# A change to a kernel

A Trainium2 kernel in Tile. Each change is traced through the code before it is run; then its result is given, and at the end why.

## The inputs

From the reference program:

~~~python
D_MODEL = 1024
BATCH = 1
SEQ = 512
DEPTH = 1
CHUNK = 64
N_MEM = 256
EPS = 1e-6
NEG_INF = -1e30
N_NORMS = 6
BRANCH_DIM = D_MODEL // 2
N_BRANCH = 3
HEAD_DIM = 64
A_Q_HEADS = BRANCH_DIM // HEAD_DIM
A_KV_HEADS = 2
A_GROUP = A_Q_HEADS // A_KV_HEADS
A_Q_DIM = A_Q_HEADS * HEAD_DIM
A_KV_DIM = A_KV_HEADS * HEAD_DIM
WINDOW = 128
WINDOW_CHUNKS = WINDOW // CHUNK
ATT_BLOCK = 128
SGU_CHUNK = 128
SGU_GROUPS = 4
SGU_DIM = BRANCH_DIM
SGU_GROUP_DIM = SGU_DIM // SGU_GROUPS
POOL_WINDOWS = (2, 4, 8, 16)
POOL_GROUPS = 4
POOL_DIM = BRANCH_DIM
POOL_GROUP_DIM = POOL_DIM // POOL_GROUPS
IN_SIZES = (A_Q_DIM, A_KV_DIM, A_KV_DIM, SGU_DIM, SGU_DIM, POOL_DIM, N_BRANCH * D_MODEL)
IN_DIM = A_Q_DIM + 2 * A_KV_DIM + 2 * SGU_DIM + POOL_DIM + N_BRANCH * D_MODEL
MEM_HEADS = 4
MEM_HEAD_DIM = 128
MEM_DIM = MEM_HEADS * MEM_HEAD_DIM
D_FF = 4 * D_MODEL
MLA_HEADS = 8
MLA_Q_RANK = 384
MLA_KV_RANK = 256
MLA_NOPE_DIM = 64
MLA_ROPE_DIM = 32
MLA_V_DIM = 64
FOX_HEADS = 8
def setup_inputs(seed=0):
    out = dict(first_inputs(seed))
    for name, value in second_inputs(seed + 1).items():
        if name != "x":
            out[name + "_2"] = value
    return out
def setup_inputs(seed=0):
    import zlib
    import numpy as np
    out = dict(_drawn_inputs(seed))
    spreads = {}
    factors = {'attn_sinks': 8.0,
     'b_ada_2': 8.0,
     'norm1_g_2': 8.0,
     'mla_qa_g_2': 8.0,
     'mla_kva_g_2': 8.0,
     'w_uq_2': 4.902,
     'mla_q_g_2': 8.0,
     'mla_k_g_2': 8.0,
     'fox_q_g_2': 8.0,
     'fox_k_g_2': 8.0,
     'b_f_2': 4.184,
     'norm2_g_2': 8.0}
    for name, (base, spread) in spreads.items():
        noise = np.random.default_rng([zlib.crc32(name.encode()), seed]).standard_normal(out[name].shape)
        drawn = base * np.exp(spread * noise) if base else spread * noise
        out[name] = __import__('jax').numpy.asarray(drawn.astype(out[name].dtype))
    for name, factor in factors.items():
        out[name] = (out[name] * factor).astype(out[name].dtype)
    return out
~~~

## The kernel

This version passes the check below. Parts that the changes do not touch are left out, as marked.

~~~python
import math
from contextlib import ExitStack
import numpy as np
import concourse.bass as bass
import concourse.tile as tile
from concourse import mybir
from concourse._compat import with_exitstack
import concourse._compat as _compat
def _warn_once_fixed(msg, *args, **kwargs):
    kwargs.pop("level", None)
    pass
_compat.warn_once_per_call_stack = _warn_once_fixed
_compat.log.warn_once_per_call_stack = _warn_once_fixed
try:
    import concourse.bass as _b
    _b.log.warn_once_per_call_stack = _warn_once_fixed
except Exception:
    pass
FT = mybir.dt.float32
FR = mybir.dt.float32r
BF = mybir.dt.bfloat16
F16 = mybir.dt.float16
I32 = mybir.dt.int32
U32 = mybir.dt.uint32
AF = mybir.ActivationFunctionType
OP = mybir.AluOpType
AX = mybir.AxisListType
PSUM = bass.MemoryType.PSUM
DRAM = bass.MemoryType.DRAM
S = 512
D = 1024
KT = 8
EPS = 1e-6
NEG = -1e30
P_LAYOUT = [
# ... lines 36 to 44 left out
P_N = _n
C_LAYOUT = [
# ... lines 47 to 54 left out
C_N = _n
# ... lines 56 to 58 left out
    def put(name, a):
        a = np.asarray(a, f)
        c[:, C_COL[name]:C_COL[name] + a.shape[1]] = a
# ... lines 62 to 80 left out
def pack_fm(w, tiles):
    k = w.shape[0] // 128
    cols = np.concatenate(tiles)
    a = w[:, cols].reshape(k, 128, len(tiles), 128)
    return np.ascontiguousarray(a.transpose(2, 1, 0, 3))
def rng_tiles(lo, hi):
    return [np.arange(i, i + 128) for i in range(lo, hi, 128)]
def col(v):
    return np.asarray(v).reshape(-1, 128).T
def lay_out(i):
    f = np.float32
    a = {}
    fm = lambda t: np.ascontiguousarray(t.reshape(t.shape[0], KT, 128).transpose(2, 1, 0))
    a["xT"] = fm(i["x"][0])
    a["memT"] = fm(i["mem"][0])
    w = i["w_in"][0]
    tiles = [np.concatenate([np.arange(j * 64, j * 64 + 64), np.arange((4 + j) * 64, (4 + j) * 64 + 64)]) for j in range(4)]
# ... lines 98 to 144 left out
    def put(name, b):
        b = np.asarray(b)
        b = b.reshape(128, -1)
        p[:, P_COL[name]:P_COL[name] + b.shape[1]] = b
# ... lines 149 to 161 left out
    gq, gk = i["mla_q_g_2"], i["mla_k_g_2"]
    z = lambda n: np.zeros(n, f)
    o = lambda n: np.ones(n, f)
    sw = lambda g: np.concatenate([g[80:96], g[64:80]])
    put("qa_e", np.concatenate([gq[:64], gq[64:], z(32)]))
    put("qb_e", np.concatenate([z(96), sw(gq)]))
# ... lines 168 to 177 left out
def tile_kernel(ctx, tc, I, out):
    nc = tc.nc
    V, A, G, T = nc.vector, nc.scalar, nc.gpsimd, nc.tensor
    per = ctx.enter_context(tc.tile_pool(name="per", bufs=1))
    dram = ctx.enter_context(tc.tile_pool(name="dram", bufs=1, space=DRAM))
    class Pools:
        pass
    pl = Pools()
    def open_psum(**bufs):
        st = ExitStack()
        pl.psum = st.enter_context(tc.tile_pool(name="psum", bufs=1, space=PSUM, reuse_waits="tile"))
        pl.banks = bufs
        return st
    def ps(name, tag, shape=(128, 512)):
        return pl.psum.tile(list(shape), FT, name=name, tag=tag, bufs=pl.banks[tag])
    x = per.tile([128, KT, S], FT, name="x")
    prm = per.tile([128, P_N], FT, name="prm")
    cst = per.tile([128, C_N], FT, name="cst")
    nc.sync.dma_start(x[:, 0], I["xT"][:, 0])
    nc.sync.dma_start(prm, I["params"])
    def P(name, j=0, n=1):
        return prm[:, P_COL[name] + j:P_COL[name] + j + n]
    def C(name, j=0, n=1):
        return cst[:, C_COL[name] + j:C_COL[name] + j + n]
    ident = C("ident", 0, 128)
    one = C("one")
    def g(name, dt=FT, shape=(128, 512)):
        return pl.g.tile(list(shape), dt, name=name, tag="g")
    def small(name, n, dt=FT):
        if n <= 8:
            return pl.sm.tile([128, n], dt, name=name, tag="s", bufs=40)
        return pl.sm.tile([128, n], dt, name=name, tag="sb", bufs=6)
    def split(h, l, src, scale=None, eng=None):
        if scale is None:
            A.activation(h, src, AF.Copy)
            (eng or V).tensor_tensor(l, src, h.bitcast(FT), op=OP.subtract)
        else:
            A.activation(h, src, AF.Copy, scale=scale)
            V.scalar_tensor_tensor(l, src, scale, h.bitcast(FT), op0=OP.mult, op1=OP.subtract)
    fillers = []
    pl.fill = .34
    count = [0]
    def fetch(ap, n=1024, eng=None, later_=None):
        r = pl.w.tile([128, 1024], FT, name="wr", tag="wr", bufs=pl.nr)
        nc.sync.dma_start(r[:, :n], ap)
        h = pl.w.tile([128, 1024], FR, name="wh", tag="wh", bufs=pl.nh)
        l = pl.w.tile([128, 1024], FR, name="wl", tag="wl", bufs=pl.nh)
        if later_ is None:
            split(h[:, :n], l[:, :n], r[:, :n], eng=eng)
        else:
            A.activation(h[:, :n], r[:, :n], AF.Copy)
            later_.append(lambda: V.tensor_tensor(l[:, :n], r[:, :n], h[:, :n].bitcast(FT), op=OP.subtract))
        count[0] += pl.fill
        if fillers and count[0] > .999:
            count[0] -= 1
            fillers.pop(0)()
        return h[:, :n], l[:, :n]
    events, clock = [], [0]
    def tick():
        clock[0] += 1
        while events and events[0][0] <= clock[0]:
            events.pop(0)[1]()
    def at_times(times, steps):
        events.extend([(clock[0] + after, f) for after, f in zip(times, steps)])
        events.sort(key=lambda e: e[0])
    def settle(done=None, c=None):
        while events and (done is None or c.start not in done):
            events.pop(0)[1]()
    def mm3(o, pairs, first=True, last=True):
        n = len(pairs)
        for j, ((wh, wl), (xh, xl)) in enumerate(pairs):
            T.matmul(o, wh, xh, start=first and j == 0, stop=False)
            T.matmul(o, wh, xl, start=False, stop=False)
            T.matmul(o, wl, xh, start=False, stop=last and j == n - 1)
            tick()
    def linear(w, X, tag="mm"):
        h, l = w if isinstance(w, tuple) else fetch(w, len(X) * 128)
        h = h.rearrange("p (k c) -> p k c", c=128)
        l = l.rearrange("p (k c) -> p k c", c=128)
        o = ps("acc", tag)
        mm3(o, [((h[:, j], l[:, j]), X[j]) for j in range(len(X))])
        return o
    def linear2(w, X):
        k = len(X)
        h, l = w if isinstance(w, tuple) else fetch(w, 2 * k * 128)
        h = h.rearrange("p (m k c) -> p m k c", m=2, k=k)
        l = l.rearrange("p (m k c) -> p m k c", m=2, k=k)
        for a in range(2):
            o = ps("acc", "mm")
            mm3(o, [((h[:, a, j], l[:, a, j]), X[j]) for j in range(k)])
            yield o
    def ss_cols(o, sq, rhs):
        for t in range(sq.shape[-1] // 128):
            T.matmul(o[:, t], sq[:, t * 128:(t + 1) * 128], rhs, start=True, stop=True)
    def rsqrt_mean(dst, src, n, inv):
        v = small("vv", n)
        V.tensor_scalar(v, src, inv, EPS, op0=OP.mult, op1=OP.add)
        G.tensor_tensor(dst, v, mhalf[:, :n], op=OP.pow)
    def turned(o, src, rows=0):
        T.transpose(o, src, ident[rows:, rows:])
    def ss_turned(dst, o, sq, w):
        for t in range(sq.shape[-1] // 128):
            turned(o[:, t * 128:(t + 1) * 128], sq[:, t * 128:(t + 1) * 128])
        V.tensor_reduce(dst, o[:, :sq.shape[-1]].rearrange("p (c n) -> p c n", n=w), axis=AX.X, op=OP.add)
    def bcast(r, name, tag="tp", nt=4):
        o = ps(name, tag)
        for t in range(nt):
            turned(o[:, t * 128:(t + 1) * 128], r[:, t:t + 1].to_broadcast([128, 128]))
        return o
    def token_rstd(sq, dim, nt=4, name="rs", tag="tp"):
        o = ps(name + "_p", tag)
        r = small(name, nt)
        if nt == 4:
            v = small("rs_", nt)
            ss_turned(v, o, sq, 128)
        else:
            v = o[:, :nt]
            ov = o[:, :nt].rearrange("p (t c) -> p t c", c=1)
            ss_cols(ov, sq, one)
        rsqrt_mean(r, v, nt, 1.0 / dim)
        return r
    class SumSq:
        def __init__(self, width=512, tag="sq"):
            self.acc, self.width, self.tag = None, width, tag
        def add(self, src):
            if self.width == 256:
                q = pl.bd.tile([128, 256], FT, name="sq", tag=self.tag, bufs=3)
            else:
                q = g("sq")
            A.activation(q, src, AF.Square)
            if self.acc is None:
                self.acc = q
            else:
                G.tensor_tensor(self.acc, self.acc, q, op=OP.add)
    st1 = ExitStack()
    pl.sm = st1.enter_context(tc.tile_pool(name="small", bufs=1))
    pl.w = st1.enter_context(tc.tile_pool(name="weights", bufs=1))
    pl.nr, pl.nh = 3, 4
    stg1 = ExitStack()
    pl.bd = stg1.enter_context(tc.tile_pool(name="boundary", bufs=1))
    pl.g = stg1.enter_context(tc.tile_pool(name="generic", bufs=32))
    sta = ExitStack()
    adp = sta.enter_context(tc.tile_pool(name="ada", bufs=1))
    st_ps = open_psum(mm=4, sc=2, tp=2)
    ada = {}
    def ada_unit(c, k):
        def run():
            r = pl.w.tile([128, 1024], FT, name="wr", tag="wr", bufs=pl.nr)
            nc.sync.dma_start(r, I["w_ada"][k * 128:(k + 1) * 128, c * 1024:(c + 1) * 1024])
            if k == 0:
                ada[c] = adp.tile([128, 1024], FT, name="adaacc", tag="adaacc", bufs=1)
# ... lines 329 to 337 left out
    ALL = slice(0, 512)
    pl.tag2 = "tp"
    HALVES = (slice(0, 256), slice(256, 512))
    def run(rests):
        f = rests.pop(0)
        if f:
            f()
    class Gained:
        def __init__(self, j0):
            self.j0, self.X, self.R, self.ss, self.done = j0, [], None, {}, set()
        def take(self, k, c=ALL):
# ... lines 349 to 351 left out
            gain = P("g_norm", self.j0 + k)
            A.activation(h[:, c], x[:, k, c], AF.Copy, scale=gain)
            if k == 0:
                self.ss[c.start] = SumSq(c.stop - c.start, "sq2")
# ... lines 356 to 358 left out
            def rest():
                V.scalar_tensor_tensor(l[:, c], x[:, k, c], gain, h[:, c].bitcast(FT), op0=OP.mult, op1=OP.subtract)
            return rest
        def sums(self, c=ALL):
            self.r = token_rstd(self.ss[c.start].acc, D, nt=(c.stop - c.start) // 128, name="nr", tag=pl.tag2)
        def finish(self, c=ALL):
            n = (c.stop - c.start) // 128
            rp = bcast(self.r, "nrb", nt=n, tag=pl.tag2)
            if self.R is None:
                self.R = g("R")
            V.tensor_copy(self.R[:, c], rp[:, :n * 128])
            return self.R
    class Collect:
        def __init__(self, j0, c=ALL):
            self.j0, self.c, self.n = j0, c, c.stop - c.start
            self.ys, self.ss = {}, SumSq(self.n)
        def take(self, m, o, keep):
            self.ss.add(o)
            A.activation(keep, o, AF.Copy, scale=P("g_norm", self.j0 + m))
            self.ys[m] = keep
        def sums(self):
            self.r = token_rstd(self.ss.acc, D, nt=self.n // 128, name="pr")
        def finish(self, then):
            rp = bcast(self.r, "prb", nt=self.n // 128)[:, :self.n]
            rests = []
            for k in range(KT):
                t = g("pt_")[:, :self.n]
                V.tensor_tensor(t, self.ys[k], rp, op=OP.mult)
                V.tensor_tensor(x[:, k, self.c], x[:, k, self.c], t, op=OP.add)
                rests.append(then(k, self.c))
                if len(rests) > (self.n == 256):
                    run(rests)
            while rests:
                run(rests)
    def there_and_back(w, first=()):
        held = list(first)
        for m in range(KT):
            if m >= len(held):
                held.append(fetch(w[m]))
            yield HALVES[0], m, held[m]
        for m in range(KT - 1, -1, -1):
            yield HALVES[1], m, held[m] if m >= KT - 4 else fetch(w[m])
    def part(X, c):
        return [(h[:, c], l[:, c]) for h, l in X]
    def norms(times, y, n, c):
        def start(f, *a):
            return lambda: f(*a)
        steps = [start(n.sums, c), start(n.finish, c)]
        if y is not None:
            steps = [y.sums, start(y.finish, n.take)] + steps
        at_times(times, steps)
    def linears_halved(ws_, n):
        os_ = [ps("acc", "mm" if i < 4 else "sc") for i in range(len(ws_))]
        for c in HALVES:
            settle(n.done, c)
            for w, o in zip(ws_, os_):
                parts = [[p.rearrange("p (k c) -> p k c", c=128) for p in hl]
                         for hl in ([w] if isinstance(w, tuple) else w)]
                nk = KT // len(parts)
                mm3(o[:, c], [((parts[j // nk][0][:, j % nk], parts[j // nk][1][:, j % nk]), p)
                              for j, p in enumerate(part(n.X, c))])
        return os_
# ... lines 421 to 427 left out
    n0 = Gained(0)
    for k in range(KT):
        n0.take(k)()
    X = n0.X
    identr = per.tile([128, 128], FR, name="identr")
    V.tensor_copy(identr, ident)
    identb = per.tile([128, 128], BF, name="identb")
    V.tensor_copy(identb, ident)
    maskw = per.tile([128, 256], BF, name="maskw")
    G.memset(maskw, 0.0)
    G.memset(maskw[0:64, 192:256], NEG)
    G.memset(maskw[64:128, 0:64], NEG)
    maskc = per.tile([128, 128], BF, name="maskc")
    io = per.tile([128, 128], FT, name="io")
    G.iota(io, pattern=[[1, 128]], base=0, channel_multiplier=-1, allow_small_or_imprecise_dtypes=True)
    V.tensor_scalar(maskc, io, 0.0, NEG, op0=OP.is_gt, op1=OP.mult)
    mhalf = per.tile([128, 64], FT, name="mhalf")
    G.memset(mhalf, -0.5)
    mod = per.tile([128, 48], FT, name="mod")
    silc = per.tile([128, 8], FT, name="silc")
    first_p = [linear(w, X) for w in w_first[:1]]
    n0.sums()
    R = n0.finish()
    first_p += [linear(w, X) for w in w_first[1:]]
    st2 = ExitStack()
    br = st2.enter_context(tc.tile_pool(name="branches", bufs=1))
    def proj_in(m):
        return linear(I["w_in"][m], X)
    def branch_tiles():
        h = br.tile([128, 4, 512], FR, name="bh", tag="bh", bufs=2)
        l = br.tile([128, 4, 512], FR, name="bl", tag="bl", bufs=2)
        return h, l
# ... lines 460 to 467 left out
    def gelu_in(o):
        z = g("suz")
        V.tensor_tensor(z, o, R, op=OP.mult)
        A.activation(z, z, AF.Gelu_apprx_tanh)
        return z
# ... lines 473 to 481 left out
        A.activation(z, o, AF.Square, accum_out=ss)
        r = small("rsv", 1)
        rsqrt_mean(r, ss, 1, 1.0 / 512)
        V.scalar_tensor_tensor(z, o, r, gs, op0=OP.mult, op1=OP.mult)
        vn.append(z)
    yh, yl = branch[1] = branch_tiles()
    for c in range(4):
# ... lines 489 to 492 left out
        V.tensor_tensor(z.rearrange("p (n i) -> p n i", n=4), o.rearrange("p (n i) -> p n i", n=4),
                        bs[:, c:c + 1].to_broadcast([128, 4, 128]), op=OP.add)
        V.tensor_tensor(z, z, u[c], op=OP.mult)
        split(yh[:, c], yl[:, c], z)
    A.activation(silc, P("c", 0, 8), AF.Tanh, scale=0.5)
    V.scalar_tensor_tensor(silc, silc, 1.0, P("c", 0, 8), op0=OP.add, op1=OP.mult)
    V.tensor_scalar(silc, silc, 0.5, None, op0=OP.mult)
# ... lines 500 to 503 left out
    for m in range(5):
        o = proj_in(m)
        d = g("qk")
        V.tensor_tensor(d, o, R, op=OP.mult)
        q.append(d)
    kk = q.pop()
    o = proj_in(5)
    vf = g("vf")
    V.tensor_tensor(vf, o, R, op=OP.mult)
# ... lines 513 to 515 left out
    vt = g("vt")
    A.activation(vt, vt_p, AF.Copy)
    yh, yl = branch[0] = branch_tiles()
    soft = {}
    def win_scores(n, kv):
# ... lines 521 to 523 left out
        for pr in range(2):
            s = ps("s", "sc").rearrange("p (a k) -> p a k", a=2)
            for a in range(2):
                j = 2 * pr + a
                T.matmul(s[:, a, c0:], q[j][rows, n * 128:(n + 1) * 128],
                         kk[rows, (n - 1) * 128 + c0:(n + 1) * 128], start=True, stop=False)
                T.matmul(s[:, a, c0:], identb, maskw[:, c0:], start=False, stop=True)
            sk = P("sinks", 4 * kv + 2 * pr, 2)
            mx = small("mx", 2)
# ... lines 533 to 550 left out
    def win_values(n):
        kbs = [1] if n == 0 else [0, 1]
        pts = {}
        for kv in range(2):
            for kb in kbs:
# ... lines 556 to 561 left out
                else:
                    A.activation(pts[kv, kb], pp, AF.Copy)
        o = ps("o", "tp")
        for kb in kbs:
# ... lines 566 to 576 left out
    NG = 8
# ... lines 578 to 580 left out
    def gate(j):
        if j >= len(order):
            return
        n, m = order[j]
        o = proj_in(18 + n * 8 + m)
        t = br.tile([128, 512], FT, name="gate", tag="gate", bufs=NG)
        V.tensor_tensor(t, o, R, op=OP.mult)
        A.activation(t, t, AF.Tanh, scale=0.5)
        gate_of[n, m] = t
# ... lines 590 to 609 left out
    for gi, w in enumerate((2, 4, 8, 16)):
        o = proj_in(14 + gi)
        c = br.tile([128, 528], FT, name="pc", tag="pc", bufs=2)
# ... lines 613 to 616 left out
        while step < w:
            lo += step
            b = br.tile([128, 528], FT, name="pb", tag="pb", bufs=2)
# ... lines 620 to 622 left out
        d = g("pd")
        V.scalar_tensor_tensor(d, a[:, 16:], 1.0 / w, c[:, 16:], op0=OP.mult, op1=OP.subtract)
        f = small("pf", 16)
        V.tensor_tensor(f, a[:, 16:32], C("poolinv", gi * 16, 16), op=OP.mult)
# ... lines 627 to 632 left out
    M = []
# ... lines 634 to 649 left out
    mp_ = st2.enter_context(tc.tile_pool(name="mem", bufs=1, reuse_waits="tile"))
    mem = mp_.tile([128, KT, 256], FT, name="mem")
    nc.sync.dma_start(mem, I["memT"])
    MX = []
    mh = mp_.tile([128, KT, 256], FR, name="mh_")
    ml = mp_.tile([128, KT, 256], FR, name="ml_")
# ... lines 656 to 660 left out
    Rm = mp_.tile([128, 256], FT, name="Rm")
    rms = []
    def mem_norm():
        rms.append(token_rstd(mss.acc, D, nt=2, name="nmr"))
        rm_p = bcast(rms[0], "nmb", nt=2)
        V.tensor_copy(Rm, rm_p[:, :256])
    mk = mp_.tile([128, 4, 256], FT, name="mk")
    mv = mp_.tile([128, 2, 512], FT, name="mv")
    n2 = Gained(16)
    at_times((3, 5, 10, 50, 55), [mem_norm, y1.sums, lambda: y1.finish(n2.take), n2.sums, n2.finish])
    pl.fill = 0
# ... lines 672 to 694 left out
    X = n2.X
    sc_m = 1.0 / math.sqrt(128)
    OM = []
    qms, pms = {}, {}
    def mem_query(hd):
        o = linear(I["w_q_mem"][hd], X)
        qms[hd] = g("qm")
        settle()
        V.tensor_tensor(qms[hd], o, n2.R, op=OP.mult)
    def mem_scores(hd):
        p = pms[hd] = mp_.tile([128, 4, 256], FT, name="pm", tag="pm", bufs=2)
# ... lines 706 to 751 left out
    pl.tag2 = "sc"
# ... lines 753 to 770 left out
    X, R = n4.X, n4.R
    st2.close()
    pl.fill = 0
    st3 = ExitStack()
    tab = st3.enter_context(tc.tile_pool(name="tables", bufs=1, reuse_waits="tile", side="right"))
    st2 = ExitStack()
    ff = st2.enter_context(tc.tile_pool(name="ffn", bufs=1, reuse_waits="tile"))
    yacc = ff.tile([128, KT, 512], FT, name="yacc")
    MAGIC = 12582912.0
# ... lines 780 to 782 left out
        V.tensor_scalar(ang, posf, invf, None, op0=OP.mult)
        kq = g("kq")
        V.tensor_scalar(kq, ang, 1.0 / (2.0 * math.pi), MAGIC, op0=OP.mult, op1=OP.add)
        V.tensor_scalar(kq, kq, MAGIC, None, op0=OP.subtract)
# ... lines 787 to 794 left out
        A.activation(cs, ang, AF.Sin, scale=0.5)
# ... lines 796 to 798 left out
    def table(sn, cs, a, b, sgn, more, name):
        bc = small("bc", 1)
        V.tensor_tensor(bc, b, sgn, op=OP.mult)
        ac = a
        if more is not None:
            ac = small("ac", 1)
            V.tensor_tensor(ac, a, more, op=OP.mult)
        t = tab.tile([128, 512], FT, name=name, tag=name)
        V.tensor_scalar(t, cs, ac, None, op0=OP.mult)
        V.scalar_tensor_tensor(t, sn, bc, t, op0=OP.mult, op1=OP.add)
        tabs[name] = t
    def rotary_tables():
        posi = g("posi", I32)
        nc.sync.dma_start(posi, bass.AP(tensor=I["pos"].tensor, offset=I["pos"].offset, ap=[[0, 128], [1, 512]]))
        posf = g("posf")
        V.tensor_copy(posf, posi)
        sn, cs = trig(posf, C("invf_e"))
        table(sn, cs, P("qa_e"), P("qb_e"), C("sgn_e"), P("ka_e"), "tq_e")
        sn, cs = trig(posf, C("invf_o"))
        table(sn, cs, P("qa_o"), P("qb_o"), C("sgn_o"), P("ka_o"), "tq_o")
        table(sn, cs, P("kpa"), P("kpb"), C("sgn_o"), None, "tk")
    pl.fill = 1
    for gr in range(4):
        U = []
        for m in range(8):
# ... lines 824 to 828 left out
            h = ff.tile([128, 512], FR, name="uh", tag="uh", bufs=10)
            l = ff.tile([128, 512], FR, name="ul", tag="ul", bufs=10)
# ... lines 831 to 845 left out
    class Modulated:
        def __init__(self, gname, sh, scl):
            self.g1 = small("g1", 8)
            self.sh = sh
            V.scalar_tensor_tensor(self.g1, mod[:, scl * 8:scl * 8 + 8], 1.0, P(gname, 0, 8), op0=OP.add, op1=OP.mult)
            self.X, self.ss, self.done = [], {}, set()
        def take(self, k, c=ALL):
            if c.start not in self.ss:
                self.ss[c.start] = SumSq(c.stop - c.start, "sq2")
            self.ss[c.start].add(x[:, k, c])
        def sums(self, c=ALL):
            self.r = token_rstd(self.ss[c.start].acc, D, nt=(c.stop - c.start) // 128, name="mr", tag=pl.tag2)
        def finish(self, c=ALL):
# ... lines 859 to 861 left out
            for k in range(KT):
                if len(self.X) == k:
                    self.X.append(pl.X())
                t = pl.bd.tile([128, 256], FT, name="mt", tag="mt", bufs=3)
# ... lines 866 to 876 left out
    def fetch_u(ap):
        r = pl.w.tile([128, 1024], FT, name="wr", tag="wr", bufs=pl.nr)
        nc.sync.dma_start(r, ap)
        parts = []
        for c in (slice(0, 512), slice(512, 1024)):
            h, l = (ff.tile([128, 512], FR, name=n, tag=n, bufs=10) for n in ("uh", "ul"))
            split(h, l, r[:, c])
            parts.append((h, l))
        return parts
    pl.X = lambda: (g("xh", FR), g("xl", FR))
# ... lines 887 to 903 left out
    X = m1.X
# ... lines 905 to 907 left out
    at = st2.enter_context(tc.tile_pool(name="attn", bufs=1, reuse_waits="tile"))
    x1 = dram.tile([128, KT, S], FT, name="x1")
    nc.sync.dma_start(x1, x)
    fq, fk = [x[:, m] for m in range(4)], [x[:, 4 + m] for m in range(4)]
    rf = at.tile([128, 64], FT, name="rf", tag="rf")
    vfox = at.tile([128, 4, 512], FT, name="vfox")
    sums = []
    def fox_sums():
        m, s = sums.pop(0)
        fp_ = ps("fss", "tp")
        v = small("fss_", 8)
        ss_turned(v, fp_, s, 64)
        rsqrt_mean(rf[:, m * 8:m * 8 + 8], v, 8, 1.0 / 64)
# ... lines 921 to 937 left out
    class LowRank:
        def __init__(self, gname, dim, name):
            self.gname, self.dim, self.name, self.parts, self.ss = gname, dim, name, [], SumSq()
        def take(self, o):
            h, l = g(self.name + "h", FR), g(self.name + "l", FR)
            split(h, l, o, P(self.gname, len(self.parts)))
            self.ss.add(o)
            self.parts.append((h, l))
        def finish(self):
            r = at.tile([128, 4], FT, name=self.name + "r", tag=self.name + "r")
            o = ps("lr_p", "tp")
            v = small("lr_", 4)
            ss_turned(v, o, self.ss.acc, 128)
            rsqrt_mean(r, v, 4, 1.0 / self.dim)
            return r
# ... lines 953 to 957 left out
    CKV, CQ = ckv.parts, cq.parts
# ... lines 959 to 963 left out
    A.activation(sq, o, AF.Square, scale=C("kpe"))
# ... lines 965 to 976 left out
    krot = at.tile([128, 512], FT, name="krot")
# ... lines 978 to 982 left out
    for m in range(4):
        o = ps("acc", "mm")
        mm3(o, [((h[:, m, k], l[:, m, k]), CKV[k]) for k in range(2)])
        zz = at.tile([128, 512], FT, name="kn", tag="kn", bufs=4)
        V.tensor_tensor(zz, o, Rckv, op=OP.mult)
# ... lines 988 to 994 left out
    vmla = at.tile([128, 4, 512], FT, name="vmla")
# ... lines 996 to 1004 left out
    rk = at.tile([128, 32], FT, name="rk", tag="rk")
    rsqrt_mean(rk, ks, 32, 1.0 / 96)
    fc = at.tile([8, 512], FT, name="fc", tag="fc")
    nfc = at.tile([8, 512], FT, name="nfc", tag="nfc")
# ... lines 1009 to 1019 left out
        A.activation(e, e, AF.Exp, scale=-1.0)
        V.tensor_scalar(d, e, 2.0, None, op0=OP.add)
        V.reciprocal(d, d)
        V.tensor_tensor(e, e, d, op=OP.mult)
        V.tensor_tensor(d, e, e, op=OP.mult)
# ... lines 1025 to 1027 left out
        V.scalar_tensor_tensor(pz, pz, 1.0, e, op0=OP.add, op1=OP.mult)
        V.tensor_scalar(z, z, 0.0, None, op0=OP.min)
        V.scalar_tensor_tensor(z, pz, -2.0, z, op0=OP.mult, op1=OP.add)
        return z, tri
    def forget_sums(z, tri):
        cp = ps("fc_p", "tp")
        for t in range(4):
            T.matmul(cp[:8, t * 128:], z[:, t * 8:(t + 1) * 8], tri[:, :512 - t * 128],
                     start=t == 0, stop=t == 3, skip_group_check=True)
        A.activation(fc, cp[:8], AF.Copy)
        A.activation(nfc, cp[:8], AF.Copy, scale=-1.0)
# ... lines 1039 to 1042 left out
    SEG = [0, 128, 384, 768]
    PSEG = [0, 512, 896, 1152]
    ATT = {}
    def start_head(i):
        p = at.tile([128, 1280], FT, name="ap", tag="ap", bufs=AP)
        if i % 2 == 0:
            sums_[i // 2] = small("asm", 8).rearrange("p (t a) -> p t a", a=2)
        ATT[i] = (p, small("anm", 4), sums_[i // 2])
# ... lines 1051 to 1064 left out
    def turn_keys(i, n_):
        p = ATT[i][0]
        if i not in PT:
            PT[i] = at.tile([128, 1280], FT, name="apt", tag="apt", bufs=2)
# ... lines 1069 to 1080 left out
    def scale_out(j):
        r = sums_.pop(j)
        V.reciprocal(r, r)
        RS[j] = at.tile([128, 512], FT, name="ox", tag="ox", bufs=1)
        A.activation(RS[j].rearrange("p (t a c) -> p t a c", t=4, a=2),
                     r[:, :, :, None].to_broadcast([128, 4, 2, 64]), AF.Copy)
    def values(j):
# ... lines 1088 to 1092 left out
        rb = at.tile([128, 512], FT, name="ob", tag="ob", bufs=2)
# ... lines 1094 to 1101 left out
        def rest():
            V.tensor_tensor(rb, o, rb, op=OP.mult)
            O[j] = g("oh", FR), g("ol", FR)
            split(*O[j], rb)
# ... lines 1106 to 1108 left out
    AP = 3
# ... lines 1110 to 1112 left out
    RX = {}
    def fox_scale(i):
        j = (i - 8) // 2
        for k, c0 in enumerate((j * 8, 32 + j * 8)):
            RX[i, k] = g("rx")
            A.activation(RX[i, k].rearrange("p (t c) -> p t c", c=64),
                         rf[:, c0:c0 + 8, None].to_broadcast([128, 8, 64]), AF.Copy)
    def fox_norm(zt, rx, parts_):
        o = ps("fb_p", "tp")
        for t in range(4):
            turned(o[:, t * 128:(t + 1) * 128], rx[:, t * 128:(t + 1) * 128])
        for y, r, gain in parts_:
            if gain is None:
                V.tensor_tensor(y[r], zt[r], o[r], op=OP.mult)
            else:
                V.scalar_tensor_tensor(y[r], zt[r], gain[r], o[r], op0=OP.mult, op1=OP.mult)
    def queries_load(j):
        h, l = fetch(I["w_uq"][j], 768)
        wuq[j] = (h.rearrange("p (m k c) -> p m k c", m=2, k=3), l.rearrange("p (m k c) -> p m k c", m=2, k=3))
# ... lines 1132 to 1156 left out
        A.activation(s, qp, AF.Square, scale=C("real_o" if a else "real_e"))
# ... lines 1158 to 1169 left out
        V.tensor_tensor(v, v, rcq, op=OP.mult)
        V.tensor_tensor(v, v, rcq, op=OP.mult)
        rq = small("rq", 4)
        rsqrt_mean(rq, v, 4, 1.0 / 96)
        def rest():
            kh = g("kh")
            lo, hi = slice(0, 64), slice(64, 128)
            nr, rr = (hi, lo) if a else (lo, hi)
            V.tensor_tensor(kh[nr], kn[j][nr], kb_p[nr], op=OP.mult)
            V.tensor_tensor(kh[rr], krot[rr], kb_p[rr], op=OP.mult)
            V.scalar_tensor_tensor(rq, rq, 96.0 ** -0.5, rcq, op0=OP.mult, op1=OP.mult)
            Q[i] = (qh, kh, rq)
# ... lines 1182 to 1196 left out
    O = {}
# ... lines 1198 to 1247 left out
    values(7)
    later.pop()()
    st_ps.close()
    st_ps = open_psum(mm=5, tp=3)
    O = [O[j] for j in range(8)]
# ... lines 1253 to 1255 left out
    hx = hs.enter_context(tc.tile_pool(name="h2", bufs=1, reuse_waits="tile", side="right"))
    pl.X = lambda: (hx.tile([128, 512], FR, name="hh", tag="hh", bufs=8),
                    hx.tile([128, 512], FR, name="hl", tag="hl", bufs=8))
    pl.tag2 = "tp"
# ... lines 1260 to 1273 left out
    X = m2.X
    stg1.close()
    st_ps.close()
    NT, ND = 128, 384
    DENSE = slice(NT, 512)
    stg1 = ExitStack()
    pl.g = stg1.enter_context(tc.tile_pool(name="generic2", bufs=4, reuse_waits="tile"))
    sp = stg1.enter_context(tc.tile_pool(name="sparse", bufs=1, reuse_waits="tile"))
    st_ps = open_psum(mm=3, sc=3, tp=2)
    XD = part(X, DENSE)
    SP0, SPN, BUD, ST, CUT = 12, 40, 3.05, 3, 69
    THREE = range(2, 32, 3)
    AHEAD = [e for e in range(4, 128) if e % 4 < 2 or (e % 4 == 2 and e // 4 in THREE)]
    ROWS = {False: (1, 1, 1, 1, 1, 1, 1, 0), True: (1, 1, 0, 1, 1, 1, 0, 1)}
    FIRST = AHEAD + [0, 1, 2, 3, 6]
    NB = len(AHEAD)
    xd = dram.tile([128, 4, D], FT, name="xd")
    Gd = dram.tile([32, 128, 12, 4, 32], FT, name="Gd")
    stash = dram.tile([NB, 128, ND], FT, name="stash")
    def up(w, dst):
        h, l = w
        h = h.rearrange("p (k c) -> p k c", c=128)
        l = l.rearrange("p (k c) -> p k c", c=128)
        o = ps("acc", "mm")[:, :ND]
        mm3(o, [((h[:, j], l[:, j]), XD[j]) for j in range(KT)])
        A.activation(dst, o, AF.Gelu_apprx_tanh)
    def ua():
        return pl.g.tile([128, ND], FT, name="ua", tag="ua")
    st2 = ExitStack()
    rt = st2.enter_context(tc.tile_pool(name="route", bufs=1, reuse_waits="tile"))
    st4 = ExitStack()
    rs = st4.enter_context(tc.tile_pool(name="scores", bufs=1, reuse_waits="tile", side="right"))
    iota = C("iota", 0, 128)
    iota2 = rt.tile([128, 128, 2], F16, name="iota2")
    V.tensor_copy(iota2, iota[:, :, None].to_broadcast([128, 128, 2]))
    iotar = rt.tile([128, 16, 16], BF, name="iotar")
    V.tensor_copy(iotar, iota[:, :16, None].to_broadcast([128, 16, 16]))
    BIGN = -3.0e38
    v16s = [rt.tile([128, 16, 16], FT, name="v16", tag="v16", bufs=4) for _ in range(4)]
    i16s = [rt.tile([128, 16, 16], U32, name="i16", tag="i16", bufs=4) for _ in range(4)]
    for b in range(4):
        QP = []
        for m in range(b * 4, b * 4 + 4):
            o = first_p[m] if m < 3 else linear(I["w_pq"][m], X)
            z = rs.tile([128, 512], FT, name="qp", tag="qp", bufs=8)
            A.activation(z, o, AF.Copy)
            QP.append(z)
        skT = rs.tile([128, 4, 128], FT, name="skT", tag="skT", bufs=2)
        nc.sync.dma_start(skT, I["skT"][:, b * 4:b * 4 + 4])
        for tt in range(4):
            v16, i16 = v16s[tt], i16s[tt]
            o = ps("scp", "sc")
            sc = rs.tile([128, 4, 128], FT, name="scr", tag="scr", bufs=2)
            for a in range(4):
                T.matmul(o[:, a * 128:(a + 1) * 128], QP[a][:, tt * 128:(tt + 1) * 128], skT[:, a], start=True, stop=True)
            A.activation(sc.rearrange("p a n -> p (a n)"), o, AF.Copy)
            for a in range(4):
                hp = b * 4 + a
# ... lines 1332 to 1337 left out
    for tt in range(4):
        for q4 in range(2):
# ... lines 1340 to 1342 left out
            z = pl.g.tile([128, 512], FT, name="ua", tag="ua")
            A.activation(z, o, AF.Copy)
            nc.sync.dma_start(xd[:, tt, q4 * 512:(q4 + 1) * 512], z)
    g2d = dram.tile([128, D], FT, name="g2d")
    for q4 in range(2):
        o = ps("g2_p", "tp")
        for j in range(4):
            c = 40 + q4 * 4 + j
            turned(o[:, j * 128:(j + 1) * 128], mod[:, c:c + 1].to_broadcast([128, 128]))
        z = pl.g.tile([128, 512], FT, name="ua", tag="ua")
        A.activation(z, o, AF.Copy)
        nc.sync.dma_start(g2d[:, q4 * 512:(q4 + 1) * 512], z)
    htok = sp.tile([128, 1024], FT, name="htok")
    for q4 in range(2):
        o = ps("ht_p", "tp")
        for j in range(4):
            h, l = X[q4 * 4 + j]
            oj = o[:, j * 128:(j + 1) * 128]
            T.matmul(oj, h[:, :NT], identr, start=True, stop=False)
            T.matmul(oj, l[:, :NT], identr, start=False, stop=True)
        A.activation(htok[:, q4 * 512:(q4 + 1) * 512], o, AF.Copy)
    urow, vrow = (sp.tile([128, 128], I32, name=n) for n in ("urow", "vrow"))
    sgate, sdot = (sp.tile([128, 128], FT, name=n) for n in ("sgate", "sdot"))
    ysp = sp.tile([128, 1024], FT, name="ysp")
    v_rows = I["peer_v"].rearrange("a b d -> (a b) d")
    def row_of(table, rows, k):
        r = sp.tile([128, 1024], FT, name="row", tag="row", bufs=NROW)
        G.indirect_dma_start(out=r, out_offset=None, in_=table,
                             in_offset=bass.IndirectOffsetOnAxis(ap=rows[:, k:k + 1], axis=0))
        return r
    def sparse_dot(k, r):
        V.scalar_tensor_tensor(r, r, 1.0, htok, op0=OP.mult, op1=OP.mult, accum_out=sdot[:, k:k + 1])
        if k % 16 == 15:
            c = sdot[:, k - 15:k + 1]
            A.activation(c, c, AF.Gelu_apprx_tanh)
    def sparse_weight(h):
        c = slice(h * 16, h * 16 + 16)
        V.tensor_tensor(sgate[:, c], sgate[:, c], sdot[:, c], op=OP.mult)
    def sparse_add(k, r):
        if k == 0:
            V.tensor_scalar(ysp, r, sgate[:, 0:1], None, op0=OP.mult)
        else:
            V.scalar_tensor_tensor(ysp, r, sgate[:, k:k + 1], ysp, op0=OP.mult, op1=OP.add)
    NROW, LAG = 4, 3
    todo, due = [], []
    for k in range(144):
        if k < 128:
            todo.append((False, k))
        if k >= 16:
            todo.append((True, k - 16))
    def sparse(n=1):
        for _ in range(n):
            if todo:
                v, k = todo.pop(0)
                due.append((v, k, row_of(v_rows if v else I["peer_u_rows"], vrow if v else urow, k)))
            if due and (len(due) > LAG or not todo):
                v, k, r = due.pop(0)
                if v:
                    if k % 16 == 0:
                        sparse_weight(k // 16)
                    sparse_add(k, r)
                else:
                    sparse_dot(k, r)
    st4 = ExitStack()
    rg = st4.enter_context(tc.tile_pool(name="gates", bufs=1, reuse_waits="tile", side="right"))
    after_up = []
    ETs, GGs, stgs = {}, {}, {}
    def small3(name, dt=FT):
        return rt.tile([128, 128], dt, name=name, tag=name, bufs=1)
    def route(tt):
        v16, i16 = v16s[tt], i16s[tt]
        ib = rt.tile([128, 16, 16], BF, name="ib", tag="ib", bufs=1)
        V.tensor_copy(ib, i16)
        vp = v16.rearrange("p (h s) k -> p h s k", s=2)
        s1, s2 = vp[:, :, 0], vp[:, :, 1]
        cand = rt.tile([128, 8, 80], FT, name="cand", tag="cand", bufs=1)
        V.tensor_tensor(cand[:, :, 0:16], s1[:, :, 0:1].to_broadcast([128, 8, 16]), s2, op=OP.add)
        V.tensor_tensor(cand[:, :, 16:72].rearrange("p h (i j) -> p h i j", j=8),
                        s1[:, :, 1:8, None].to_broadcast([128, 8, 7, 8]),
                        s2[:, :, None, 0:8].to_broadcast([128, 8, 7, 8]), op=OP.add)
        V.tensor_tensor(cand[:, :, 72:80], s1[:, :, 8:16], s2[:, :, 0:1].to_broadcast([128, 8, 8]), op=OP.add)
        yield 1.1
        ts_ = rt.tile([128, 8, 16], FT, name="ts_", tag="ts_", bufs=1)
        pi = rt.tile([128, 8, 16], U32, name="pi", tag="pi", bufs=1)
        for h0 in range(0, 8, 2):
# ... lines 1428 to 1432 left out
            for h in two:
                V.match_replace(cand[:, h], ts_[:, h, 0:8], cand[:, h], BIGN)
            for h in two:
                V.max(ts_[:, h, 8:16], cand[:, h])
            for h in two:
                V.max_index(pi[:, h, 8:16], ts_[:, h, 8:16], cand[:, h])
            yield 1.5
        ex = sgate if tt == 0 else small3("ex")
        exv = ex.rearrange("p (h k) -> p h k", k=16)
        V.tensor_tensor(exv, ts_, ts_[:, :, 0:1].to_broadcast([128, 8, 16]), op=OP.subtract)
        A.activation(ex, ex, AF.Exp)
        pf, fl, w8, jj, ii = (small3(n) for n in ("pf", "fl", "w8", "jj", "ii"))
        V.tensor_copy(pf, pi.rearrange("p h k -> p (h k)"))
        V.tensor_scalar(fl, pf, 0.125, 1.4375, op0=OP.mult, op1=OP.subtract)
        V.tensor_scalar(fl, fl, MAGIC, MAGIC, op0=OP.add, op1=OP.subtract)
        V.tensor_scalar(w8, pf, 72.0, 0.0, op0=OP.subtract, op1=OP.max)
        V.scalar_tensor_tensor(ii, fl, 0.0, w8, op0=OP.max, op1=OP.add)
        V.scalar_tensor_tensor(jj, fl, -8.0, pf, op0=OP.mult, op1=OP.add)
        V.scalar_tensor_tensor(jj, jj, 8.0, w8, op0=OP.subtract, op1=OP.subtract)
        V.tensor_scalar(fl, pf, 8.0, 8.0, op0=OP.is_ge, op1=OP.mult)
        V.tensor_tensor(jj, jj, fl, op=OP.add)
        V.tensor_scalar(fl, pf, 16.0, 8.0, op0=OP.is_ge, op1=OP.mult)
        V.tensor_tensor(jj, jj, fl, op=OP.subtract)
        yield 2.0
        iv = ib.rearrange("p (h s) k -> p h s k", s=2)
        E = []
        for side, rank in ((0, ii), (1, jj)):
            rb = small3("rb", BF)
            V.tensor_copy(rb, rank)
            e = small3("e%d" % side)
            oh = rt.tile([128, 8, 16, 16], BF, name="oh", tag="oh", bufs=1)
            V.tensor_tensor(oh, rb.rearrange("p (h k) -> p h k", k=16)[:, :, None, :].to_broadcast([128, 8, 16, 16]),
                            iotar[:, None].to_broadcast([128, 8, 16, 16]), op=OP.is_equal)
            yield 1.3
            V.tensor_tensor(oh, oh, iv[:, :, side, :, None].to_broadcast([128, 8, 16, 16]), op=OP.mult)
            yield 2.2
            for n in (8, 4, 2):
                V.tensor_tensor(oh[:, :, :n], oh[:, :, :n], oh[:, :, n:2 * n], op=OP.add)
            V.tensor_tensor(e.rearrange("p (h k) -> p h k", k=16), oh[:, :, 0], oh[:, :, 1], op=OP.add)
            E.append(e)
            yield 1.3
        sm = small("gsm", 8)
        V.reduce_sum(sm, exv, axis=AX.X)
        V.reciprocal(sm, sm)
        V.tensor_tensor(exv, exv, sm[:, :, None].to_broadcast([128, 8, 16]), op=OP.mult)
        if tt == 0:
            V.scalar_tensor_tensor(pf, E[0], 128.0, E[1], op0=OP.mult, op1=OP.add)
            V.tensor_copy(urow, pf)
            V.scalar_tensor_tensor(fl, E[1], 128.0, E[0], op0=OP.mult, op1=OP.add)
            V.tensor_copy(vrow, fl)
            yield 1.2
            return
        et = rt.tile([128, 64, 2, 2], F16, name="et", tag="et", bufs=2)
        gsc = rt.tile([128, 128], FT, name="gsc", tag="gsc", bufs=2)
        def turn():
            tp_ = ps("rt_p", "sc")
            for j, src in enumerate((E[0], E[1], ex)):
                turned(tp_[:, j * 128:(j + 1) * 128], src)
            A.activation(et, tp_[:, :256].rearrange("p (a g t) -> p g a t", a=2, t=2), AF.Copy)
            A.activation(gsc, tp_[:, 256:384], AF.Copy, scale=16384.0)
        after_up.append(turn)
        yield 0
        gg = rt.tile([128, 64, 2, 2], F16, name="gg", tag="gg", bufs=2)
        gsv = gsc.rearrange("p (g t) -> p g t", t=2)
        V.tensor_copy(gg[:, :, 0], gsv)
        V.tensor_tensor(gg[:, :, 1], gsv, gg[:, :, 0], op=OP.subtract)
        ETs[tt], GGs[tt] = et, gg
        yield 0.3
    B8 = [128, 8, 128, 2]
    def by_token(v, g):
        return v[:, g:g + 4].rearrange("p g a t -> p (g a) t")[:, :, None, :].to_broadcast(B8)
    def gate_set(tt, bl, t8):
        g = bl * 16 + t8 * 4
        o1, o2 = (rg.tile(B8, F16, name=n, tag=n, bufs=2) for n in ("oh1", "oh2"))
        V.tensor_tensor(o1, iota2[:, None].to_broadcast(B8), by_token(ETs[tt], g), op=OP.is_equal)
        V.tensor_tensor(o2.rearrange("p (g a) e t -> p g a e t", a=2),
                        o1.rearrange("p (g a) e t -> p g a e t", a=2)[:, :, 1:2].to_broadcast([128, 4, 2, 128, 2]),
                        by_token(GGs[tt], g).rearrange("p (g a) e t -> p g a e t", a=2), op=OP.mult)
        def products():
            if t8 == 0:
                stgs[0] = rg.tile([128, 128, 32], FT, name="stg", tag="stg", bufs=2)
            stg = stgs[0]
            for g4 in range(2):
                gp = ps("gp", ("tp", "sc")[g4]).rearrange("p (t e) -> p t e", t=4)
                for a in range(4):
                    j, t = 2 * (2 * g4 + a // 2), a % 2
                    T.matmul(gp[:, a], o1[:, j, :, t], o2[:, j, :, t], start=True, stop=False)
                    T.matmul(gp[:, a], o1[:, j, :, t], o2[:, j + 1, :, t], start=False, stop=True)
                t4 = t8 * 8 + g4 * 4
                A.activation(stg[:, :, t4:t4 + 4].rearrange("p e t -> p t e"), gp, AF.Copy, scale=1.0 / 16384)
            if t8 == 3:
                nc.sync.dma_start(Gd[:, :, tt * 4 - 4 + bl].rearrange("g p e t -> p g e t"),
                                  stg.rearrange("p (g e) t -> p g e t", e=4))
        after_up.append(products)
    def routing():
        yield from route(0)
        nxt = route(1)
        for c in nxt:
            yield c
            if c == 0:
                break
        for tt in range(1, 4):
            now, nxt = nxt, route(tt + 1) if tt < 3 else iter(())
            if tt == 1:
                for _ in range(3):
                    yield next(nxt)
            yield from now
            for bl in range(4):
                for t8 in range(4):
                    gate_set(tt, bl, t8)
                    yield 2.3
                    c = next(nxt, None)
                    if c is not None:
                        yield c
    steps = routing()
    loads, As = {}, {}
# ... lines 1549 to 1551 left out
    in_order.__enter__()
    spent, lows = [0.0], []
    def ahead(i):
        e2 = FIRST[i]
        if i and i + 2 < len(FIRST):
            loads[i + 2] = fetch(I["peer_u"][FIRST[i + 2]], later_=lows)
        if i >= SP0 and i < NB:
            sparse((i - SP0 + 1) * SPN // (NB - SP0) - (i - SP0) * SPN // (NB - SP0))
        while spent[0] < BUD * (i + 1 - ST):
            c = next(steps, None)
            if not c:
                break
            spent[0] += c
        while lows:
            lows.pop(0)()
        t = ua()
        up(loads.pop(i), t)
        if i < NB:
            nc.sync.dma_start(stash[i], t)
        else:
            As[e2 // 4, e2 % 4] = t
        while after_up:
            after_up.pop(0)()
    for i in range(CUT):
        ahead(i)
# ... lines 1577 to 1580 left out
    ex_ = st2.enter_context(tc.tile_pool(name="experts", bufs=1, reuse_waits="tile"))
    g2b = ex_.tile([128, D], FT, name="g2b")
    nc.sync.dma_start(g2b, g2d)
    rows_out = out.rearrange("(t p) d -> p t d", p=128)
    def back(tt):
        return x[:, 2 * tt:2 * tt + 2].rearrange("p a c -> p (a c)")
    def leave(tt, c, y):
        z = pl.g.tile([128, 512], FT, name="ua", tag="ua")
        xr = back(tt)[:, c]
        V.tensor_tensor(z, y, g2b[:, c], op=OP.mult)
        V.tensor_tensor(xr, xr, z, op=OP.add)
        nc.sync.dma_start(rows_out[:, tt, c], xr)
    def sparse_out():
        for half in range(2):
            c = slice(half * 512, half * 512 + 512)
            leave(0, c, ysp[:, c])
    Gs, Ws, VVs, ups = {}, {}, {}, {}
    def gates_load(gr):
        Gs[gr] = ex_.tile([128, 12, 4, 32], FT, name="Gt", tag="Gt", bufs=2)
        nc.sync.dma_start(Gs[gr], Gd[gr])
        for j in range(4):
            if gr * 4 + j in AHEAD:
                As[gr, j] = ua()
                nc.sync.dma_start(As[gr, j], stash[AHEAD.index(gr * 4 + j)])
    def up_load(gr, j):
        if gr * 4 + j in AHEAD:
            return
        ups[gr, j] = fetch(I["peer_u"][gr * 4 + j], eng=V)
    def up_now(gr, j):
        As[gr, j] = ua()
        up(ups.pop((gr, j)), As[gr, j])
    pend = []
    def weigh(gr, j):
        a = As.pop((gr, j))
        V.tensor_tensor(a.rearrange("p (b t) -> p b t", t=32), a.rearrange("p (b t) -> p b t", t=32),
                        Gs[gr][:, :, j], op=OP.mult)
        h = ex_.tile([128, ND], FR, name="ah", tag="ah", bufs=8)
        l = ex_.tile([128, ND], FR, name="al", tag="al", bufs=8)
        A.activation(h, a, AF.Copy)
        pend.append(lambda: V.tensor_tensor(l, a, h.bitcast(FT), op=OP.subtract))
        Ws[gr, j] = (h, l)
    def rest():
        while pend:
            pend.pop(0)()
    def down_load(n, eng=None):
        r = back(n % 4)
        nc.sync.dma_start(r, I["peer_v"][n])
        h = ex_.tile([128, 1024], FR, name="vh", tag="vh", bufs=4)
        l = ex_.tile([128, 1024], FR, name="vl", tag="vl", bufs=4)
        split(h, l, r, eng=eng)
        VVs[n] = (h, l)
    def down(n, todo_):
        vh, vl = VVs[n]
        wh, wl = Ws[n // 4, n % 4]
        for k, (w, v) in enumerate(((wh, vh), (wl, vh), (wh, vl))):
            for tt, half in todo_:
                T.matmul(kept[tt, half], w[:, tt * 128:(tt + 1) * 128], v[:, half * 512:half * 512 + 512],
                         start=n == 0 and k == 0, stop=n == 127 and k == 2, skip_group_check=True)
    UP, UPL, WEIGH = {1: 2, 4: 3}, {1: 2, 5: 3}, {1: 0, 3: 1, 5: 2, 7: 3}
# ... lines 1640 to 1691 left out
def kernel(**inputs):
# ... lines 1693 to 1696 left out
    arrays = {f"in_{n}_dram": np.ascontiguousarray(a) for n, a in lay_out({k: np.asarray(v) for k, v in inputs.items()}).items()}
    nc = _bacc.Bacc("TRN2", target_bir_lowering=False, num_devices=1)
    I = {n[3:-5]: nc.dram_tensor(n, a.shape, _mybir.dt.from_np(a.dtype), kind="ExternalInput").ap()
         for n, a in arrays.items()}
    out = nc.dram_tensor("out_0_dram", (S, D), FT, kind="ExternalOutput").ap()
# ... lines 1702 to 1707 left out
~~~

## The check

Each version is built for the chip and then run in the instruction-level simulator with its race detector on. The run must end, and the outputs must be finite and agree with the reference within bounds. A version can fail by a data race, a semaphore race, a deadlock, NaN or inf, wrong values, a read of memory that it has not written, or a refusal by the build. The simulator fills memory that was never written with NaN and refuses most reads of bytes that still belong to an earlier tile. Tile gives a tile its slot at its first write; tiles of one tag take their slots in the order in which the code first writes them, while other ready work may be reordered; a deadlock over slots is found when the kernel is built.

## Change 1, to the kernel above

~~~diff
--- before.py
+++ after.py
@@ -226,7 +226,7 @@
             split(h[:, :n], l[:, :n], r[:, :n], eng=eng)
         else:
             A.activation(h[:, :n], r[:, :n], AF.Copy)
-            later_.append(lambda: V.tensor_tensor(l[:, :n], r[:, :n], h[:, :n].bitcast(FT), op=OP.subtract))
+            later_.append(lambda e: e.tensor_tensor(l[:, :n], r[:, :n], h[:, :n].bitcast(FT), op=OP.subtract))
         count[0] += pl.fill
         if fillers and count[0] > .999:
             count[0] -= 1
@@ -1409,10 +1409,16 @@
     ETs, GGs, stgs = {}, {}, {}
     def small3(name, dt=FT):
         return rt.tile([128, 128], dt, name=name, tag=name, bufs=1)
+    TOPK = 1.5
     def route(tt):
         v16, i16 = v16s[tt], i16s[tt]
         ib = rt.tile([128, 16, 16], BF, name="ib", tag="ib", bufs=1)
         V.tensor_copy(ib, i16)
+        wide = []
+        for side in range(2):
+            w = rg.tile([128, 8, 16, 16], BF, name="wide", tag="oh2", bufs=2)
+            A.activation(w, ib.rearrange("p (h s) k -> p h s k", s=2)[:, :, side, :, None].to_broadcast([128, 8, 16, 16]), AF.Copy)
+            wide.append(w)
         vp = v16.rearrange("p (h s) k -> p h s k", s=2)
         s1, s2 = vp[:, :, 0], vp[:, :, 1]
         cand = rt.tile([128, 8, 80], FT, name="cand", tag="cand", bufs=1)
@@ -1436,7 +1442,7 @@
                 V.max(ts_[:, h, 8:16], cand[:, h])
             for h in two:
                 V.max_index(pi[:, h, 8:16], ts_[:, h, 8:16], cand[:, h])
-            yield 1.5
+            yield TOPK
         ex = sgate if tt == 0 else small3("ex")
         exv = ex.rearrange("p (h k) -> p h k", k=16)
         V.tensor_tensor(exv, ts_, ts_[:, :, 0:1].to_broadcast([128, 8, 16]), op=OP.subtract)
@@ -1454,7 +1460,6 @@
         V.tensor_scalar(fl, pf, 16.0, 8.0, op0=OP.is_ge, op1=OP.mult)
         V.tensor_tensor(jj, jj, fl, op=OP.subtract)
         yield 2.0
-        iv = ib.rearrange("p (h s) k -> p h s k", s=2)
         E = []
         for side, rank in ((0, ii), (1, jj)):
             rb = small3("rb", BF)
@@ -1464,7 +1469,7 @@
             V.tensor_tensor(oh, rb.rearrange("p (h k) -> p h k", k=16)[:, :, None, :].to_broadcast([128, 8, 16, 16]),
                             iotar[:, None].to_broadcast([128, 8, 16, 16]), op=OP.is_equal)
             yield 1.3
-            V.tensor_tensor(oh, oh, iv[:, :, side, :, None].to_broadcast([128, 8, 16, 16]), op=OP.mult)
+            V.tensor_tensor(oh, oh, wide[side], op=OP.mult)
             yield 2.2
             for n in (8, 4, 2):
                 V.tensor_tensor(oh[:, :, :n], oh[:, :, :n], oh[:, :, n:2 * n], op=OP.add)
@@ -1557,13 +1562,15 @@
             loads[i + 2] = fetch(I["peer_u"][FIRST[i + 2]], later_=lows)
         if i >= SP0 and i < NB:
             sparse((i - SP0 + 1) * SPN // (NB - SP0) - (i - SP0) * SPN // (NB - SP0))
+        top = False
         while spent[0] < BUD * (i + 1 - ST):
             c = next(steps, None)
             if not c:
                 break
             spent[0] += c
+            top = top or c == TOPK
         while lows:
-            lows.pop(0)()
+            lows.pop(0)(G if top else V)
         t = ua()
         up(loads.pop(i), t)
         if i < NB:
~~~

### Trace

1. The hunks, in order.
 - `fetch`: the deferred residual becomes `lambda e: e.tensor_tensor(...)`. It touches tiles `wr`, `wh`, `wl`.
 - `TOPK = 1.5` is defined before `route`.
 - `route`: two tiles `wide`, [128, 8, 16, 16] BF, are taken from pool `rg` under tag "oh2", `bufs=2`. ScalarE writes them from `ib`.
 - `yield 1.5` becomes `yield TOPK`.
 - `iv` is removed, and the multiply reads `wide[side]`.
 - `ahead`: flag `top` is added, and `lows.pop(0)(G if top else V)` replaces the bare call.

2. The deferred residual. With `later_` set, the lambda now needs one argument. The printed `later_` caller is `loads[i + 2] = fetch(..., later_=lows)`, and the printed drain passes one. Loads for i = 0, 1 and 2, and the drain after CUT, may sit in left-out lines, which are not guessed at. With `e` = G the operands are `l`, `r` and `h.bitcast(FT)`, all SBUF, 1024 fp32 elements from partition 0. The Trainium skill bars GpSimd from PSUM, and none is here. Tile orders `up`'s matmul behind the write of `l` whichever engine makes it. This closes.

3. `top` and `TOPK`. `c == TOPK` compares 1.5 with the yielded costs 1.1, 1.5, 2.0, 1.3, 2.2, 0, 0.3, 2.3 and 1.2. Only the top-k steps equal it. `top` is reset at each `ahead` call, before the loop. A `c` of 0 or None breaks before the comparison, so no unset name is read.

4. Shape and bytes of `wide`. 8·16·16 = 2048 elements at 2 bytes is 4096 bytes per partition. `B8` = [128, 8, 128, 2] in F16 is also 2048 elements, 4096 bytes. The tag's slots do not grow, so there is no new space. `rg` is opened before `route` is defined, so the pool exists.

5. Values of `wide`. The source is `ib` viewed as (h s) k, side picked, broadcast over the last dim: [128, 8, 16, 16] with the same index order as the old `iv[:, :, side, :, None]`. The entries are indices up to 127, exact in bf16, and ScalarE copies them through fp32. The multiply therefore yields the old product. `ib` has `bufs=1` and is now read only by the two copies, both after `V.tensor_copy(ib, i16)`. Values hold.

6. The slot order on tag "oh2". The old users were the `o2` tiles of `gate_set`, two slots. The new users sit between them, so the sequence of first writes must be followed.
 `routing()` runs `route(0)` to its end. It takes both slots with `wide`, reads `wide[0]` and `wide[1]`, and no `gate_set` lies between. Both are free afterwards. `route(1)` then runs to its `yield 0`, past both reads. Again both are free.

7. Then tt = 1: `now` is the rest of `route(1)`, `nxt = route(2)`, and `for _ in range(3): yield next(nxt)` advances `route(2)` through 1.1, 1.5, 1.5. Its first lines write `wide[0]` and `wide[1]`, so both "oh2" slots are now occupied by `route(2)`. `yield from now` writes `gg` and ends.
 Next comes `gate_set(1, 0, 0)`, whose `o2` is a third tile of tag "oh2" with `bufs=2`. Its first write is `V.tensor_tensor(o2...)`, which needs the slot of `route(2)`'s `wide[0]`.

8. When is that `wide[0]` read for the last time? By hand, the steps of `route(2)` still to come after three are: 1.5, 1.5, 2.0, then 1.3 (the is_equal into `oh`), and only the step after that issues `V.tensor_tensor(oh, oh, wide[0])`. One `next(nxt)` follows each `gate_set`:
 - after gate set 1: 1.5
 - after gate set 2: 1.5
 - after gate set 3: 2.0
 - after gate set 4: 1.3
 - after gate set 5: the read of `wide[0]`, 2.2
 - after gate set 7: the read of `wide[1]`, since 1.3 and a second 1.3 precede it.
 So five `o2` tiles are written in the code before the first of the two slots is let go.

9. Is the point reached within the printed loop? `route(0)` costs 1.1 + 6.0 + 2.0 + 9.6 + 1.2 = 19.9 and `route(1)` 18.7 up to its 0, in all 38.6. The three steps add 4.1 and `gg` 0.3, giving 43.0. The bound is 3.05·(i − 2), which is 45.75 at i = 17. `CUT` is 69, so the first gate set comes around i = 17, well inside.

10. Could the blocked `o2` write be overtaken? The reader of `wide[0]` is a VectorE instruction, as is the write of `o2`. The VectorE queue is strict FIFO by the Trainium skill, so if `o2` is placed first, the reader behind it never runs, and the slot is never released. The remaining way out is that the scheduler places the reader first. Its inputs (`cand`, `pi`, `rb`, `oh`, `iotar`) do not depend on `gate_set(1, ...)`, so a free reordering could hoist it.
 Against that stands `in_order.__enter__()`, entered before `ahead` is defined. Its definition is in left-out lines 1549 to 1551. By its name, and by the hand-placed interleaving of `steps`, `lows` and `after_up`, it keeps code order over this stretch. Under code order the cycle is complete: `o2` waits on the release of `wide[0]`, and that release waits on a read queued after `o2`.

11. Does the next trip repeat it? For tt = 2, `nxt = route(3)` starts after `gate_set(2, 0, 0)`. Its two `wide` tiles take both slots once the earlier `o2` tiles are read. `gate_set(2, 0, 1)` then asks for a slot held by `route(3)` until its side loop. The same cycle recurs, so this is not an accident of the three early steps.

12. Does sharing corrupt data instead? A tile gets a slot only after release of the earlier one, and `products` reads its own `o1`, `o2` after their writes. No stale read or race arises from the tag itself. The harm is only in waiting.

13. Weighing. The engine switch, the values, the shapes and the space all close. The fault is the pair of "oh2" slots held by `route(tt + 1)` across at least four `gate_set` calls that need the same tag. It is expected to show at the build as a deadlock over slots, first at `gate_set(1, 0, 0)`. The doubt is the unseen definition of `in_order`: with free reordering the reader could go ahead and the version would pass.

Verdict before the run: it deadlocks (chance of passing: 12 in 100).

### Result

The version deadlocked.

~~~text
DeadlockException: Deadlock detected!
Tile oh2_12349 (needed by I-12351, InstTensorTensor from kernel.py::1513) is waiting for a slot of tag 'oh2' (without tag= or offset=, a tile's tag is its name) of pool 'gates' (bufs=2); all of that tag's slots are held by wide_12276, wide_12278.
Tile wr_12626 (needed by I-12627, InstDMACopy from kernel.py::222) is waiting for a slot of tag 'wr' (without tag= or offset=, a tile's tag is its name) of pool 'weights' (bufs=3); all of that tag's slots are held by wr_12412, wr_12470, wr_12543.
If the tiles on a line above must be live at the same time, raise bufs= for their tag or give some of them another tag.
  line 1709, in kernel: with _tile.TileContext(nc) as tc:
~~~

## Trying a fix

Steps 7, 8 and 10 found it: `oh2_12349` is the `o2` of `gate_set(1, 0, 0)`, and `wide_12276` and `wide_12278` are the pair that `route(2)` holds. `wr_12626` likely waits behind that jam. Each `wide` has to be written and read between two yields.

~~~diff
--- before.py
+++ after.py
@@ -1415,9 +1415,4 @@
         ib = rt.tile([128, 16, 16], BF, name="ib", tag="ib", bufs=1)
         V.tensor_copy(ib, i16)
-        wide = []
-        for side in range(2):
-            w = rg.tile([128, 8, 16, 16], BF, name="wide", tag="oh2", bufs=2)
-            A.activation(w, ib.rearrange("p (h s) k -> p h s k", s=2)[:, :, side, :, None].to_broadcast([128, 8, 16, 16]), AF.Copy)
-            wide.append(w)
         vp = v16.rearrange("p (h s) k -> p h s k", s=2)
         s1, s2 = vp[:, :, 0], vp[:, :, 1]
@@ -1470,5 +1465,7 @@
                             iotar[:, None].to_broadcast([128, 8, 16, 16]), op=OP.is_equal)
             yield 1.3
-            V.tensor_tensor(oh, oh, wide[side], op=OP.mult)
+            wide = rg.tile([128, 8, 16, 16], BF, name="wide", tag="oh2", bufs=2)
+            A.activation(wide, ib.rearrange("p (h s) k -> p h s k", s=2)[:, :, side, :, None].to_broadcast([128, 8, 16, 16]), AF.Copy)
+            V.tensor_tensor(oh, oh, wide, op=OP.mult)
             yield 2.2
             for n in (8, 4, 2):
~~~

No `gate_set` falls between the write and the last read of `wide`, and the tag keeps two slots of 4096 bytes. The new risk is two `o2` tiles whose `products` still wait in `after_up` when `wide` is written. Two gate sets with a route step between them need 2.3 + 1.3 = 3.6 before the `wide` step, above the 3.05 of one `ahead` call, so one slot is free. `ib` outlives both copies. A pass is likely; only left-out lines or the GpSimd residual could hide another fault. Chance of passing: 87 in 100.

The patched version passed the check.

The run confirms that writing and reading each `wide` between two yields cures the deadlock; the version was not run on a chip. It gives up the early copy, which now stands directly before its reader.

"has to be written and read between two yields" is too strong: a tag of its own would also break the cycle, if its slots fit in SBUF.

"2.3 + 1.3 = 3.6 before the `wide` step": 3.6 precedes the second gate set; `wide` comes after 5.9.

## Why change 1 failed

The rule comes from the message and the code: tiles of one tag share its slots, and a slot returns only after the holder's last use, here its last read. Before the change `iv` was a view of `ib` and took no slot. In the printed lines only the `o2` tiles used "oh2", and their reader, `products`, is drained from `after_up` in each `ahead` call.

On a chip. The build stops while the instructions are being ordered, so no program exists and nothing reaches a chip.

The trace in hindsight. The forecast was right, by the right cause. Steps 7 and 8 decided it.

Step 8 is false in one place: "after gate set 7: the read of `wide[1]`". After gate set 5 come 1.3 (gate set 6), 1.3 from the second `is_equal` (gate set 7), and the read with 2.2 after gate set 8.

Recounting 19.9, 18.7, 38.6, 43.0 and 45.75 holds.

Step 10 rested on the left-out definition of `in_order`; the result shows that no reordering saved the build, not what those lines say. The recurrence in step 11 at tt = 2 was not run, since the build stopped earlier. The patched version keeps the GpSimd residual and passes, so that part of the change was not the fault.

To carry over. When a new tile borrows an existing tag, go through the first writes of that tag in code order and count, at each, how many earlier tiles of the tag have a read still to come. If that count reaches `bufs` and the code order is kept, the write waits for a read placed behind it. Other tiles of the tag that were already read for the last time do not count.
